# A change to a kernel

A Trainium2 kernel in raw Bass. Each change is traced through the code before it is run; then its result is given, and at the end why.

## The inputs

From the reference program:

~~~python
D_MODEL = 1024
BATCH = 1
SEQ = 1024
DEPTH = 1
CHUNK = 64
CONV_CH = D_MODEL // 2
CONV_WIDTH = 31
RET_HEADS = 8
RET_DV = (D_MODEL // 2) // RET_HEADS
RET_DK = RET_DV // 2
D_MIX = CONV_CH + RET_HEADS * RET_DV
N_MEM = 256
XATTN_HEADS = 4
XATTN_HEAD_DIM = D_MODEL // XATTN_HEADS
D_FF = 4 * D_MODEL
ROPE_BASE = 10000.0
EPS = 1e-6
IN_SPLITS = (CONV_CH, CONV_CH, RET_HEADS * RET_DK, RET_HEADS * RET_DK, RET_HEADS * RET_DV, RET_HEADS * RET_DV)
D_IN = sum(IN_SPLITS)
GRID_W = 64
CTX_LEN = 256
N_HEADS = 8
N_KV_HEADS = 2
HEAD_DIM = 64
GQA_GROUP = N_HEADS // N_KV_HEADS
ATT_WIDTH = N_HEADS * HEAD_DIM
KV_WIDTH = N_KV_HEADS * HEAD_DIM
CONV_WIDTH_2 = D_MODEL - ATT_WIDTH
CONV_GROUPS = 8
CONV_K = 3
WINDOW = 128
BLOCK = 128
ROPE_THETA = 10000.0
N_EXPERTS = 16
EC_CAPACITY_FACTOR = 2
D_EXPERT = 1024
IN_WIDTH = ATT_WIDTH + 2 * KV_WIDTH + 3 * CONV_WIDTH_2
_drawn_inputs = setup_inputs
def setup_inputs(seed=0):
    out = dict(first_inputs(seed))
    for name, value in second_inputs(seed + 1).items():
        if name != "x":
            out[name + "_2"] = value
    return out
def setup_inputs(seed=0):
    import zlib
    import numpy as np
    out = dict(_drawn_inputs(seed))
    spreads = {}
    factors = {'norm_mix_w': 2.868,
     'conv_b': 3.204,
     'conv_ln_w': 5.297,
     'conv_ln_b': 6.616,
     'ret_gn_w': 6.232,
     'norm_xattn_w': 8.0,
     'norm_mem_w': 8.0,
     'norm_mlp_w': 3.073,
     'ctx_2': 3.867,
     'b_ada_2': 4.615,
     'sink_2': 8.0,
     'g_ffn_2': 3.066}
    for name, (base, spread) in spreads.items():
        noise = np.random.default_rng([zlib.crc32(name.encode()), seed]).standard_normal(out[name].shape)
        drawn = base * np.exp(spread * noise) if base else spread * noise
        out[name] = __import__('jax').numpy.asarray(drawn.astype(out[name].dtype))
    for name, factor in factors.items():
        out[name] = (out[name] * factor).astype(out[name].dtype)
    return out
~~~

## The kernel

This version passes the check below. Parts that the changes do not touch are left out, as marked.

~~~python
from contextlib import ExitStack
import numpy as np
import concourse.bass as bass
from concourse import mybir
from concourse.alu_op_type import AluOpType as ALU
ACT = mybir.ActivationFunctionType
F32 = mybir.dt.float32
F32R = mybir.dt.float32r
BF16 = mybir.dt.bfloat16
I32 = mybir.dt.int32
U32 = mybir.dt.uint32
AX = mybir.AxisListType.X
P = 128
S = 1024
D = 1024
NT = S // P
# ... lines 17 to 20 left out
HR, DK, DV = 8, 32, 64
MEM = 256
XH, XD = 4, 256
# ... lines 24 to 32 left out
CI = 0
CO = CI + P
CF = CO + P
CM = CF + 16
CC2 = CM + 2 * P
# ... lines 38 to 49 stand in the diff
    c[:, CO:CO + P] = 1.0 / CC
    c[:, CF:CF + 16] = (10000.0 ** (-np.arange(16) / 16.0)).astype(np.float32)
    i = np.arange(P)
    c[:, CM:CM + P] = np.where(i[None, :] >= i[:, None], 0.0, BIG)
    c[:, CM + P:CM + 2 * P] = np.where(i[None, :] <= i[:, None], 0.0, BIG)
# ... lines 55 to 62 left out
    r = np.zeros((P, RPERS), np.float64)
    g = 1.0 - 2.0 ** (-5.0 - np.arange(HR))
    scale = DK ** -0.5
    for h in range(HR):
        m = g[h] ** np.abs(i[:, None] - i[None, :]) * ((i[:, None] // 64) <= (i[None, :] // 64))
        r[:, RM + h * P:RM + (h + 1) * P] = m * scale
        rows = slice(32 * (h % 4), 32 * (h % 4) + 32)
# ... lines 70 to 76 stand in the diff
          norm_xattn_w, norm_mem_w, xq_w, xkv_w, xo_w, norm_mlp_w, mlp_up_w, mlp_down_w, norm_f_w,
          c_2, ctx_2, c_ctx_2, w_ada_2, b_ada_2, g_mix_2, w_in_2, conv_w_2, sink_2, w_out_2, g_ffn_2,
          w_router_2, w_gate_2, w_up_2, w_down_2, g_final_2, consts, rconsts, out):
    mod_d = nc.dram_tensor("mod_rows", (2, 6 * D), F32, kind="Internal").ap()
# ... lines 81 to 84 left out
    K = 1024
    O_RAW, O_WH, O_WL = BASE, BASE + 16 * K, BASE + 32 * K
    O_AH, O_AL = BASE + 48 * K, BASE + 80 * K
    O_R = BASE + 112 * K
    O_S = O_R + 80 * K + 512
    O_T = O_S + 7 * K + 256
    def at(name, shape, dt, off):
        return nc.alloc_sbuf_tensor_at(name, shape, dt, offset=off)
# ... lines 93 to 106 left out
    VT = at("vectors_T", [P, 4, 37], F32, o); o += 608
# ... lines 108 to 119 left out
    YC = at("conv_out", [P, 4, S], F32, O_R + 16 * K + 512)
    QK = at("ret_qk", [P, NT, 512], F32, O_R + 32 * K + 512)
    V = at("ret_v", [P, NT, 512], F32, O_R + 48 * K + 512)
    G = at("ret_gate", [P, NT, 512], F32, O_R + 64 * K + 512)
    SQ = at("conv_squares", [P, 4, S], F32, O_R)
    CH = at("conv_hi", [P, 4, S], F32R, O_R + 16 * K + 512)
    CL = at("conv_lo", [P, 4, S], F32R, O_R)
# ... lines 127 to 129 left out
    CS1 = at("cos_sin", [P, 2, NT, 16], F32, o); o += 1024
    RT = at("rope_tmp", [P, 4, 256], F32, o); o += 4096
    o_state = o
    ANG = at("angle", [P, NT, 16], F32, o)
# ... lines 134 to 148 stand in the diff
    o = O_AL
    QKT = at("ret_qk_T", [P, 4, P], F32, o); o += 2048
    QBD = at("ret_q_heads", [P, 2, 4, P], F32, o); o += 4096
    QX = at("ret_q_decayed", [P, 2, 2, P], F32, o); o += 2048
    KZ = at("ret_k_decayed", [P, 2, 256], F32, o); o += 2048
    ST = at("ret_scores", [P, 8, P], F32, o); o += 4096
# ... lines 155 to 163 left out
    XM = at("x_max", [P, 16, 2], F32, O_R + 32 * K)
    XL = at("x_sum", [P, 16, 2], F32, O_R + 32 * K + 128)
    KX = at("x_k_T", [P, 8, MEM], F32, O_R + 32 * K + 512)
    VX = at("x_v", [P, 2, D], F32, O_R + 40 * K + 512)
    PX = at("x_probs", [P, 2, 512], F32, O_T)
# ... lines 169 to 226 left out
    BK = [PAIR[i // 2][:, 512 * (i % 2):512 * (i % 2 + 1)] for i in range(8)]
    with ExitStack() as stack:
        def sem(name):
            return stack.enter_context(nc.semaphore(name))
        w_raw = [sem("w_raw0"), sem("w_raw1")]
        w_hi, w_ready, w_used = sem("w_hi_made"), sem("w_ready"), sem("w_used")
        acc_ready, acc_act, acc_dve = sem("acc_ready"), sem("acc_free_act"), sem("acc_free_dve")
        nm_sd, nm_xn, nm_tp, nm_hi, nm_lo = (sem(s) for s in ("nm_sd", "nm_xn", "nm_tp", "nm_hi", "nm_lo"))
        nm_sq = sem("nm_sq")
        cst_in, x_in, vec_in, gain_in = sem("cst_in"), [sem(f"x_in{t}") for t in range(NT)], sem("vec_in"), sem("gain_in")
        dve_link, act_link, pool_link = sem("dve_link"), sem("act_link"), sem("pool_link")
        links = {"dve": 0, "act": 0, "pool": 0}
        def dlink(ins):
            links["dve"] += 1
            ins.then_inc(dve_link, 1)
            nc.vector.wait_ge(dve_link, links["dve"])
# ... lines 243 to 253 left out
        T_QK, T_V, T_G = plan(8, "d"), plan(8, "a"), plan(8, "a")
# ... lines 255 to 263 left out
        B_IN, B_WO, B_XQ, B_KV, B_XR, B_XO, B_ML = 0, 5, 7, 8, 12, 13, 15
# ... lines 265 to 267 left out
        for b_, n_ in ((B_IN, T_C + 8), (1, T_C + 16), (2, T_QK + 8), (3, T_V + 8), (4, T_G + 8), (B_WO, T_WO + 8),
                       (B_WO + 1, T_WO + 16), (B_KV, T_MK + 4), (B_KV + 1, T_MK + 8), (B_KV + 2, T_MV + 2),
# ... lines 270 to 282 left out
        def w_source(b, half):
            def cols(w, lo, n=512):
                return w[:, lo:lo + n].rearrange("(k p) n -> p k n", p=P)[:, 4 * half:4 * half + 4, :], n
            if b < 2:
                return [cols(w_in, CC * a + 256 * b, 256)[0] for a in range(2)], 512
            if b < B_WO:
                return cols(w_in, CC * b)
            if b < B_XQ:
                return cols(w_out, 512 * (b - B_WO))
# ... lines 292 to 300 left out
        def sp_load(b, half, src, width=512, when=None):
# ... lines 302 to 308 left out
        def split_hi(b, off=0, width=512):
            for j in range(4):
                half = j // 2
                if j % 2 == 0:
                    nc.scalar.wait_ge(w_raw[half], off * 16 + 16 * (b + 1) + 16 * min(b + 1, 2))
                if b >= 1 and j < 3:
                    nc.scalar.wait_ge(w_used, off * 3 + 3 * (b - 1) + j + 1)
                elif b >= 1:
                    nc.scalar.wait_ge(acc_ready, off * 12 + LAST[b - 1] + 1)
                nc.scalar.activation(WH[:, 2 * j:2 * j + 2, 0:width], raw[:, half, 2 * (j % 2):2 * (j % 2) + 2, 0:width],
                                     ACT.Copy).then_inc(w_hi, 1)
        def split_lo(b, off=0, width=512):
            for j in range(4):
                nc.vector.wait_ge(w_hi, off * 4 + 4 * b + j + 1)
                nc.vector.tensor_tensor(WL[:, 2 * j:2 * j + 2, 0:width],
                                        raw[:, j // 2, 2 * (j % 2):2 * (j % 2) + 2, 0:width],
                                        WH[:, 2 * j:2 * j + 2, 0:width], ALU.subtract).then_inc(w_ready, 1)
        def mm3(o_, lh, ll, rh, rl, start, stop):
            nc.tensor.matmul(o_, lh, rh, start=start, stop=False)
# ... lines 328 to 334 stand in the diff
            for t in range(lo, hi):
                n = n0 + t - lo
                if before:
                    before(t)
# ... lines 339 to 343 left out
                for k in range(8):
                    if t == lo and k % 2 == 0:
# ... lines 346 to 348 left out
                    if t == hi - 1 and k in (1, 3, 5):
# ... lines 350 to 353 left out
        def gemm_features(b, n0, before=None, after=None, off=0):
# ... lines 355 to 369 left out
        def norm_stats(i, src, junk=None):
            if i >= 2:
                nc.scalar.wait_ge(nm_tp, 2 * (i - 1))
            nc.scalar.activation(XN[:, i % 2, :] if junk is None else junk, src, ACT.Square,
                                 accum_out=SS[:, i:i + 1]).then_inc(nm_sq, 1)
            nc.scalar.wait_ge(nm_sq, i + 1)
            nc.scalar.activation(SD[:, i:i + 1], SS[:, i:i + 1], ACT.Sqrt, bias=EPSC[:, 0:1],
                                 scale=1.0 / D).then_inc(nm_sd, 1)
        def norm_rows(i, src, shift=None, gain=GAIN):
            nc.vector.wait_ge(nm_sd, i + 1)
            dlink(nc.vector.reciprocal(RS[:, i:i + 1], SD[:, i:i + 1]))
            r = nc.vector.scalar_tensor_tensor(out=XN[:, i % 2, :], in0=src, scalar=RS[:, i:i + 1], in1=gain[:, :],
                                               op0=ALU.mult, op1=ALU.mult)
            if shift is not None:
                dlink(r)
# ... lines 385 to 396 left out
        def norm_hi(i, dst):
            for hb in range(2):
                q = 2 * i + hb
                nc.scalar.wait_ge(nm_tp, q + 1)
                nc.scalar.activation(dst[:, 4 * hb:4 * hb + 4, :], BK[4 + q % 4][:, :].rearrange("p (c n) -> p c n", c=4),
                                     ACT.Copy).then_inc(nm_hi, 1)
        def norm_lo(i, hi, dst):
            for hb in range(2):
                q = 2 * i + hb
                nc.vector.wait_ge(nm_hi, q + 1)
                nc.vector.tensor_tensor(dst[:, 4 * hb:4 * hb + 4, :],
                                        BK[4 + q % 4][:, :].rearrange("p (c n) -> p c n", c=4),
                                        hi[:, 4 * hb:4 * hb + 4, :], ALU.subtract).then_inc(nm_lo, 1)
# ... lines 410 to 413 left out
        def plain_stats(j, src):
            if j >= 1:
                nc.scalar.wait_ge(pl_sd, j)
            nc.scalar.activation(JUNK[:, :], src, ACT.Square, accum_out=SS[:, 44 + j:45 + j]).then_inc(pl_sq, 1)
            nc.scalar.wait_ge(pl_sq, j + 1)
            nc.scalar.activation(SD[:, 44 + j:45 + j], SS[:, 44 + j:45 + j], ACT.Sqrt, bias=EPSC[:, 0:1],
                                 scale=1.0 / D).then_inc(pl_sd, 1)
        def plain_rows(j, rows):
            nc.vector.wait_ge(pl_sd, j + 1)
            dlink(nc.vector.reciprocal(RS[:, 44 + j:45 + j], SD[:, 44 + j:45 + j]))
            nc.vector.scalar_tensor_tensor(out=rows, in0=rows, scalar=RS[:, 44 + j:45 + j], in1=GF[:, :],
                                           op0=ALU.mult, op1=ALU.mult).then_inc(pl_x, 1)
        def residual_act(b, n0, ni, last=True):
            split_hi(b + 1)
            for t in range(NT):
                if t == 7 and last:
                    split_hi(b + 2)
# ... lines 431 to 435 left out
        def residual_dve(b, n0, ni, gain_count, loaded=None):
            for half in range(2):
                if half == 1:
                    nc.vector.wait_ge(gain_in, gain_count)
                for t in range(NT):
                    if t == 7:
                        split_lo(b + half + 1)
# ... lines 443 to 460 left out
        ada_in = [sem("ada_in0"), sem("ada_in1")]
        bias_in, mod_made, mod_out = sem("bias_in"), sem("mod_made"), [sem("mod_out0"), sem("mod_out1")]
        ada_n, ada_free, ada_acc = sem("ada_products"), sem("ada_piece_used"), sem("ada_acc")
        c_tp, c_silu = sem("c_transposed"), sem("c_silu")
        vt_sb = sem("vectors_ready")
        pad_done = sem("pad_done")
        trig = sem("trig_ready")
        conv_n = sem("conv_ops")
        ret_tp, ret_qx, ret_k, ret_kz = sem("ret_qk_T"), sem("ret_q_decayed"), sem("ret_k_copied"), sem("ret_kz")
        ret_s, ret_st, ret_y, ret_kv, ret_state = (sem(s) for s in ("ret_s", "ret_masked", "ret_y_sum", "ret_kv_sum", "ret_state_new"))
# ... lines 471 to 478 stand in the diff
            sem("xa_" + s) for s in ("scores", "max", "exp", "probs", "probs_T", "copied", "out", "hi", "lo"))
        u_sq, u_hi, u_lo = sem("hidden_squared"), sem("hidden_hi_made"), sem("hidden_lo_made")
        mod_in, gain_made = sem("mod_rows_in"), sem("gain_made")
        wr_in, gt2_in = sem("router_w_in"), sem("gate_row2_in")
        pl_sq, pl_sd, pl_x = sem("final_sum"), sem("final_rms"), sem("final_rows")
        x_saved = sem("x_saved")
        rt_tp, rt_cp, kz_zero = sem("rot_transposed"), sem("rot_copied"), sem("k_zeroed")
        u2_pad, c2_n, c2_hi, c2_lo = sem("short_conv_pad"), sem("short_conv_ops"), sem("short_conv_hi"), sem("short_conv_lo")
        at_s, at_m, at_e, at_t, at_c, at_o, at_on, at_ot, at_hi, at_lo = (
            sem("wa_" + s) for s in ("scores", "max", "exp", "probs_T", "copied", "out", "normed", "out_T", "hi", "lo"))
        h2_out, x3_out = [sem("h2_out0"), sem("h2_out1")], sem("x3_out")
        x3_new, rt_r, rt_m, rt_e, rt_a, rt_at, rt_ac = (
            sem("router_" + s) for s in ("x", "sum", "max", "exp", "aff", "aff_T", "aff_copied"))
        tk, tk_tp, tk_out = sem("topk"), sem("topk_T"), sem("topk_out")
        ew_in, ew_half = [sem(f"expert_w_in{i}") for i in range(6)], [sem(f"expert_w_half{i}") for i in range(3)]
        xs_in, y_out, y_free = sem("expert_rows_in"), sem("expert_out_stored"), sem("expert_out_free")
        ex_xl = sem("ex_rows_lo")
        W_SPLIT = 4 * (B_W2 + 2)
        ex_xt, ex_xc, ex_g, ex_sg, ex_u, ex_he, ex_ht, ex_hc, ex_d, ex_y, ex_gv = (
            sem("ex_" + s) for s in ("rows_T", "rows_copied", "gate", "silu", "up", "hidden", "hidden_T", "hidden_copied",
                                     "down", "out", "gate_col"))
        fin_out = sem("final_out")
        block = stack.enter_context(nc.Block())
        @block.sync
        def _(sp):
# ... lines 504 to 515 left out
            load_blocks(1, B_WO)
            load_blocks(B_WO, B_ML)
# ... lines 518 to 569 left out
        def _(pool):
# ... lines 571 to 580 left out
                pool.dma_start(POS[:, :], positions[0].rearrange("(t p) -> p t", p=P)).then_inc(vec_in, 16)
            row(SINK[:, :], sink_2[0], vec_in)
            for v in range(2):
                pool.dma_start(mod_d[v:v + 1, :], b_ada_2).then_inc(bias_in, 16)
# ... lines 585 to 592 stand in the diff
            row(GNW[:, :], ret_gn_w, ret_in)
# ... lines 594 to 605 stand in the diff
                    pool.wait_ge(ret_k, t + 2)
                    if t >= 2:
                        pool.wait_ge(ret_y, t)
                    pool.tensor_tensor(QX[:, (t + 1) % 2, :, :], QKT[:, 0:2, :],
# ... lines 610 to 622 stand in the diff
            row(GAIN[:, :], norm_mem_w, gain_in)
            pool.wait_ge(xa_lo, 16)
            row(GAIN[:, :], norm_mlp_w, gain_in)
            pool.wait_ge(nm_tp, 2 * N_B2)
# ... lines 627 to 711 left out
        def _(act):
            act.wait_ge(pad_done, 1)
            for t in range(NT):
# ... lines 715 to 718 left out
                if t == 4:
                    split_hi(0)
            norm_hi(N_MIX + 7, a_hi(7))
            act.wait_ge(c_tp, 1)
            act.activation(CS[:, :, :], BK[2][:, 0:16].rearrange("p (a k) -> p a k", a=2), ACT.Silu).then_inc(c_silu, 1)
            def sigmoid_half(i):
                c, part, h = CONV_ORDER[i]
                if part == "b":
                    act.wait_ge(acc_ready, T_C + i + 1)
                    act.activation(YC[:, c, h * 512:(h + 1) * 512], acc(T_C + i)[:, :], ACT.Sigmoid).then_inc(acc_act, 1)
            for i in range(7):
                sigmoid_half(i)
            split_hi(1)
# ... lines 732 to 735 left out
            split_hi(2)
            split_hi(3)
            for t in range(NT):
                if t == 7:
                    split_hi(4)
                act.wait_ge(acc_ready, T_V + t + 1)
                for h in range(HR):
                    c = slice(DV * h, DV * (h + 1))
                    i_ = act.activation(V[:, t, c], acc(T_V + t)[:, c], ACT.Copy, accum_out=VS[:, 0, h:h + 1])
                alink(i_)
                alink(act.activation(VS[:, 1, :], VS[:, 0, :], ACT.Copy, scale=-1.0 / DV))
                for h in range(HR):
                    c = slice(DV * h, DV * (h + 1))
                    i_ = act.activation(V[:, t, c], acc(T_V + t)[:, c], ACT.Identity, bias=VS[:, 1, h:h + 1])
                i_.then_inc(acc_act, 1)
            for t in range(NT):
                act.wait_ge(acc_ready, T_G + t + 1)
                act.activation(G[:, t, :], acc(T_G + t)[:, :], ACT.Silu).then_inc(acc_act, 1)
            def ret_copy(t):
                act.wait_ge(ret_tp, t + 1)
                if t >= 1:
                    act.wait_ge(ret_s, t)
                if t >= 2:
                    act.wait_ge(ret_qx, t - 1)
# ... lines 760 to 809 stand in the diff
            for m in range(2):
                norm_stats(N_MEM + m, MX[:, m, :])
            def query_copy(qb, m, n):
                h, c = m // 4, m % 4
                act.wait_ge(acc_ready, n + 1)
                act.activation(QT[:, 4 * qb + c, h * 512:(h + 1) * 512], acc(n), ACT.Copy).then_inc(acc_act, 1)
            for m in range(8):
                if m == 7:
                    split_hi(B_KV)
# ... lines 819 to 821 left out
            for kb in range(2):
                for c in range(4):
                    if c == 3:
                        split_hi(B_KV + kb + 1)
                    n = T_MK + 4 * kb + c
                    act.wait_ge(acc_ready, n + 1)
                    act.activation(KX[:, 4 * kb + c, :], acc(n)[:, 0:MEM], ACT.Copy).then_inc(acc_act, 1)
            for vb in range(2):
                for m in range(2):
                    if m == 1:
                        split_hi(B_KV + vb + 3)
                    n = T_MV + 2 * vb + m
                    act.wait_ge(acc_ready, n + 1)
                    act.activation(VX[:, m, 512 * vb:512 * (vb + 1)], acc(n), ACT.Copy).then_inc(acc_act, 1)
            for m in range(8):
                if m == 7:
                    split_hi(B_XO)
                query_copy(1, m, T_XR + m)
            for u in range(16 + 2):
                if u < 16:
# ... lines 842 to 844 left out
                    for h in range(2):
                        i_ = act.activation(PX[:, u % 2, 256 * h:256 * (h + 1)], BK[4 + u % 2][:, 256 * h:256 * (h + 1)], ACT.Exp,
                                            bias=XM[:, u, h:h + 1], scale=XD ** -0.5, accum_out=XL[:, u, h:h + 1])
                    i_.then_inc(xa_e, 1)
                if 1 <= u <= 16:
# ... lines 850 to 853 left out
                    act.activation(PT[:, w % 2, :, :], BK[6 + w % 2].rearrange("p (c n) -> p c n", c=4), ACT.Copy).then_inc(xa_pt, 1)
                if u >= 2:
# ... lines 856 to 858 left out
                    act.activation(AH[:, 4 * hp:4 * hp + 4, tok(t)], BK[w % 4].rearrange("p (c n) -> p c n", c=4),
                                   ACT.Copy).then_inc(xa_hi, 1)
            residual_act(B_XO, T_XO, N_MLP)
            def hidden_hi(m, f):
                h, c = m // 4, m % 4
                act.wait_ge(u_sq, f * 8 + m + 1)
                act.activation(UH[:, c, h * 512:(h + 1) * 512], UF[:, m % 2, :], ACT.Copy).then_inc(u_hi, 1)
            def mlp_block(f):
                for m in range(8):
                    if m == 7:
                        split_hi(B_ML + 1, off=2 * f)
# ... lines 870 to 875 left out
            def mod_copy(f, i, first=False):
# ... lines 877 to 879 left out
                act.activation(MODB[:, i, :], BK[6 + i][0:2, :], ACT.Copy).then_inc(mod_made, 1)
            def with_ada(f, first=False):
# ... lines 882 to 884 left out
                split_hi(B_ML + 2, off=2 * f)
            mlp_block(0)
            split_hi(B_ML + 2)
# ... lines 888 to 892 left out
            for t in range(NT + 2):
                if t < NT:
                    if t == NT - 1:
                        split_hi(B_I2)
# ... lines 897 to 908 left out
            def rot_copy(r):
                act.wait_ge(rt_tp, r + 1)
                ps = BK[4 + r % 4]
                if r < 8:
                    act.activation(QT2[:, :, tok(r)], ps.rearrange("p (c n) -> p c n", c=4), ACT.Copy).then_inc(rt_cp, 1)
                    return
                act.wait_ge(kz_zero, 2)
                i_ = tok(r - 8)
# ... lines 917 to 919 left out
                act.activation(KZ4[64:128, 1, i_], ps[64:128, P:2 * P], ACT.Copy).then_inc(rt_cp, 1)
# ... lines 921 to 928 left out
            for m in range(8):
# ... lines 930 to 935 left out
                act.activation(U2[:, c, 1 + h * 512:1 + (h + 1) * 512], acc(T_CG + m), ACT.Copy).then_inc(acc_act, 1)
# ... lines 937 to 939 left out
            for c in range(4):
                act.activation(AH[:, 4 + c, :], C2[:, c, :], ACT.Copy).then_inc(c2_hi, 1)
            for v in range(64 + 7):
                if v < 64:
# ... lines 944 to 950 left out
                    act.activation(ES2[:, v:v + 1], NM2[:, v:v + 1], ACT.Exp, bias=SINK[:, h:h + 1]).then_inc(at_e, 1)
                if v >= 6 and (v - 6) % 8 == 7:
                    t = (v - 6) // 8
                    act.wait_ge(at_ot, t + 1)
                    act.activation(AH[:, 0:4, tok(t)], BK[6 + t % 2].rearrange("p (c n) -> p c n", c=4), ACT.Copy).then_inc(at_hi, 1)
# ... lines 956 to 960 left out
            def router_copy(t):
                act.wait_ge(rt_at, t + 1)
                act.activation(AFT[:, tok(t)], BK[6 + t % 2][0:NE, P:2 * P], ACT.Copy).then_inc(rt_ac, 1)
            def h2_copy(t):
                for hb in range(2):
# ... lines 966 to 969 left out
                    act.activation(HTR[:, t % 2, 4 * hb:4 * hb + 4, :], BK[4 + q % 2].rearrange("p (c n) -> p c n", c=4),
                                   ACT.Copy).then_inc(nm_hi, 1)
# ... lines 972 to 985 left out
            def expert_w_hi(slot, e):
                act.wait_ge(ew_in[slot], 16 * e + 16)
                for j in range(2):
                    act.activation(EWH[slot][:, 2 * j:2 * j + 2, :], EW[slot][:, 2 * j:2 * j + 2, :], ACT.Copy).then_inc(w_hi, 1)
            def expert_rows_hi(e):
                act.wait_ge(ex_xt, e + 1)
                act.activation(XTH[:, :, :], PAIR[3][:, :].rearrange("p (c n) -> p c n", c=8), ACT.Copy).then_inc(ex_xc, 1)
# ... lines 993 to 1001 left out
            def expert_act(e, more=True, first=False):
# ... lines 1003 to 1005 left out
                act.activation(SG[:, :], PAIR[0][:, :], ACT.Silu).then_inc(ex_sg, 1)
# ... lines 1007 to 1013 left out
                act.activation(HTE[:, :, :], PAIR[3][:, :].rearrange("p (c n) -> p c n", c=8), ACT.Copy).then_inc(ex_hc, 1)
# ... lines 1015 to 1022 left out
        def _(dve):
# ... lines 1024 to 1034 left out
            dve.tensor_copy(VT[:, :, :], BK[3][:, 64:212].rearrange("p (c r) -> p c r", c=4)).then_inc(vt_sb, 1)
# ... lines 1036 to 1045 left out
            for n, (turn, back) in enumerate(((0.25, np.pi / 2), (0.0, 0.0))):
# ... lines 1047 to 1054 left out
                dlink(dve.tensor_scalar(a, a, float(back), None, ALU.add))
                dlink(dve.tensor_scalar(kk, a, float(1 / TWO_PI), MAGIC, ALU.mult, ALU.add))
                dlink(dve.tensor_scalar(kk, kk, MAGIC, None, ALU.subtract))
                dlink(dve.scalar_tensor_tensor(out=a, in0=kk, scalar=-TWO_PI, in1=a, op0=ALU.mult, op1=ALU.add))
                dlink(dve.tensor_scalar(a, a, 3.1415925, None, ALU.min))
                dlink(dve.tensor_scalar(a, a, -3.1415925, None, ALU.max))
            dve.tensor_copy(POSF[:, 0:1], POS[:, 0:1]).then_inc(trig, 1)
            dve.wait_ge(pad_done, 2)
            def gated_half(i):
                c, part, h = CONV_ORDER[i]
                if part == "a":
                    dve.wait_ge(acc_act, freed(T_C + i - 1)[1])
                    dve.wait_ge(acc_ready, T_C + i + 1)
                    dve.tensor_tensor(U[:, c, PADT + h * 512:PADT + (h + 1) * 512], acc(T_C + i)[:, :],
                                      YC[:, c, h * 512:(h + 1) * 512], ALU.mult).then_inc(acc_dve, 1)
            taps_done, last_tap, taps_n = [0] * 4, [0] * 4, [0, -1]
            def conv_taps(n, channels):
                for _ in range(n):
# ... lines 1073 to 1076 left out
                    w = VT[:, c, j:j + 1]
                    if j == 0:
                        i1 = max(i for i, (cc, part, h) in enumerate(CONV_ORDER) if cc == c and part == "a")
                        dve.wait_ge(acc_dve, freed(T_C + i1)[1])
                        i_ = dve.tensor_scalar(YC[:, c, :], src, w, VT[:, c, 31:32], ALU.mult, ALU.add)
                    else:
                        dve.wait_ge(conv_n, last_tap[c])
                        i_ = dve.scalar_tensor_tensor(out=YC[:, c, :], in0=src, scalar=w, in1=YC[:, c, :],
                                                      op0=ALU.mult, op1=ALU.add)
                    i_.then_inc(conv_n, 1)
# ... lines 1087 to 1090 left out
            def rope(t):
                dve.wait_ge(acc_ready, T_QK + t + 1)
                ps = acc(T_QK + t)[:, :].rearrange("p (h a f) -> p h a f", a=2, f=16)
                co = CS1[:, 0, t, :].unsqueeze(1).to_broadcast([P, 16, 16])
                si = CS1[:, 1, t, :].unsqueeze(1).to_broadcast([P, 16, 16])
# ... lines 1096 to 1101 left out
                dlink(dve.tensor_tensor(tmp[3], ps[:, :, 1, :], co, ALU.mult))
                q = QK[:, t, :].rearrange("p (h a f) -> p h a f", a=2, f=16)
                dve.tensor_tensor(q[:, :, 0, :], tmp[0], tmp[1], ALU.subtract)
# ... lines 1105 to 1108 left out
            split_lo(1)
# ... lines 1110 to 1117 left out
            split_lo(2)
            gated_half(15)
            dve.wait_ge(trig, 2)
            for t in range(NT):
                if t == 7:
                    split_lo(3)
# ... lines 1124 to 1127 left out
            split_lo(4)
            conv_taps(4 * TAPS - taps_n[0], [0, 1, 2, 3])
            dve.memset(STATE[:, :, :], 0.0).then_inc(ret_state, 1)
            dve.wait_ge(ret_in, 32)
# ... lines 1132 to 1137 left out
            def ret_mask(t):
# ... lines 1139 to 1141 left out
                for g in range(2):
                    i_ = dve.tensor_tensor(ST[:, 4 * g:4 * g + 4, :], BK[5 + g][:, :].rearrange("p (h n) -> p h n", h=4),
                                           RMK[:, 512 * g:512 * (g + 1)].rearrange("p (h n) -> p h n", h=4), ALU.mult)
                i_.then_inc(ret_st, 1)
            def ret_state_new(t):
                dve.wait_ge(ret_kv, t + 1)
                dlink(dve.tensor_tensor(TKV[:, :, :], BK[0][:, :].rearrange("p (g n) -> p g n", g=2),
                                        RC[:, 256:768].rearrange("p (g n) -> p g n", g=2), ALU.mult))
# ... lines 1150 to 1156 stand in the diff
                dve.wait_ge(ret_sq, t + 1)
                dve.tensor_reduce(YST[:, 1, :], YSQ[:, :].rearrange("p (h f) -> p h f", f=DV), AX, ALU.add).then_inc(ret_var, 1)
            def ret_scale(t):
                dve.wait_ge(ret_sd, t + 1)
                dlink(dve.reciprocal(YST[:, 3, :], YST[:, 2, :]))
                dve.wait_ge(ret_yg, t + 1)
                yd = YD[:, t % 2, :].rearrange("p (h f) -> p h f", f=DV)
                dve.tensor_tensor(yd, yd, YST[:, 3, :].unsqueeze(2).to_broadcast([P, 8, DV]), ALU.mult).then_inc(ret_yn, 1)
            def ret_c(t):
# ... lines 1166 to 1184 stand in the diff
                if t >= 1:
                    ret_var_sum(t - 1)
# ... lines 1187 to 1219 stand in the diff
            for m in range(2):
                norm_rows(N_MEM + m, MX[:, m, :])
            for m in range(2):
                norm_lo(N_MEM + m, MTH[:, :, tok(m)], MTL[:, :, tok(m)])
            for b in range(B_KV, B_XO + 1):
                split_lo(b)
            for u in range(16 + 3):
                if u < 16:
                    dve.wait_ge(xa_s, u + 1)
                    ps = BK[4 + u % 2].rearrange("p (h n) -> p h n", h=2)
                    dlink(dve.tensor_reduce(XM[:, u, :], ps, AX, ALU.max))
                    dve.tensor_scalar(XM[:, u, :], XM[:, u, :], -XD ** -0.5, None, ALU.mult).then_inc(xa_m, 1)
                if u >= 3:
# ... lines 1233 to 1235 left out
                    dve.tensor_tensor(AL[:, 4 * hp:4 * hp + 4, tok(t)], BK[w % 4].rearrange("p (c n) -> p c n", c=4),
                                      AH[:, 4 * hp:4 * hp + 4, tok(t)], ALU.subtract).then_inc(xa_lo, 1)
                if u < 16:
                    dve.wait_ge(xa_e, u + 1)
                    dlink(dve.reciprocal(XL[:, u, :], XL[:, u, :]))
                    for h in range(2):
                        pr = PX[:, u % 2, 256 * h:256 * (h + 1)]
                        i_ = dve.tensor_scalar(pr, pr, XL[:, u, h:h + 1], None, ALU.mult)
                    i_.then_inc(xa_p, 1)
            residual_dve(B_XO, T_XO, N_MLP, 64)
            ADA_AT = [1, 3, 5, 7]
            def hidden_lo(m, f):
                h, c = m // 4, m % 4
                dve.wait_ge(u_hi, f * 8 + m + 1)
                dve.tensor_tensor(UL[:, c, h * 512:(h + 1) * 512], UF[:, m % 2, :], UH[:, c, h * 512:(h + 1) * 512],
                                  ALU.subtract).then_inc(u_lo, 1)
            def ada_piece(f, i, both, first=False):
# ... lines 1253 to 1258 left out
                for k in (kk, kk + 1):
                    for v in vs:
# ... lines 1261 to 1263 left out
                        else:
                            dve.wait_ge(ada_n, done + (len(vs) * (k - 1) + v + 1))
                            ins = dve.scalar_tensor_tensor(out=sums, in0=w, scalar=CS[:, v, k:k + 1], in1=sums,
# ... lines 1267 to 1270 left out
            def mlp_block(f, after=None, both=None, first=False):
                for m in range(8):
                    if m == 7:
                        split_lo(B_ML + 1, off=2 * f)
# ... lines 1275 to 1281 left out
                for q in range(16):
                    if q == 15:
                        split_lo(B_ML + 2, off=2 * f)
# ... lines 1285 to 1369 left out
            for j in range(3):
                for c in range(4):
                    if j == 0:
                        i_ = dve.tensor_scalar(C2[:, c, :], U2[:, c, 0:S], VT[:, c, 34:35], None, ALU.mult)
                    else:
                        dve.wait_ge(c2_n, 4 * (j - 1) + c + 1)
                        i_ = dve.scalar_tensor_tensor(out=C2[:, c, :], in0=U2[:, c, j:j + S], scalar=VT[:, c, 34 + j:35 + j],
                                                      in1=C2[:, c, :], op0=ALU.mult, op1=ALU.add)
                    i_.then_inc(c2_n, 1)
# ... lines 1379 to 1386 left out
            for c in range(4):
                dve.wait_ge(c2_hi, c + 1)
                dve.tensor_tensor(AL[:, 4 + c, :], C2[:, c, :], AH[:, 4 + c, :], ALU.subtract).then_inc(c2_lo, 1)
            for v in range(64 + 7):
# ... lines 1391 to 1404 left out
                if v >= 4 and (v - 4) % 8 == 7:
# ... lines 1406 to 1413 left out
                    dve.tensor_tensor(OT[:, :].rearrange("p (h f) -> p h f", f=AD), BK[6 + t % 2].rearrange("p (h f) -> p h f", f=AD),
                                      ls.unsqueeze(2).to_broadcast([P, 8, AD]), ALU.mult).then_inc(at_on, 1)
                if v >= 6 and (v - 6) % 8 == 7:
                    t = (v - 6) // 8
                    dve.wait_ge(at_hi, t + 1)
                    dve.tensor_tensor(AL[:, 0:4, tok(t)], BK[6 + t % 2].rearrange("p (c n) -> p c n", c=4), AH[:, 0:4, tok(t)],
                                      ALU.subtract).then_inc(at_lo, 1)
# ... lines 1421 to 1434 left out
            for half in range(2):
                for t in range(NT + (4 if half else 0)):
                    if t < NT:
# ... lines 1438 to 1446 left out
                        i_ = dve.tensor_tensor(xs, xs, tmp, ALU.add)
                        if half == 1:
                            i_.then_inc(x3_new, 1)
# ... lines 1450 to 1486 left out
            def expert_w_lo(slot, e):
                for j in range(2):
                    c = slice(2 * j, 2 * j + 2)
                    dve.wait_ge(w_hi, 8 * e + (W_SPLIT + 2 * slot + j + 1))
                    dve.tensor_tensor(EWL[slot][:, c, :], EW[slot][:, c, :], EWH[slot][:, c, :], ALU.subtract).then_inc(w_ready, 1)
            def expert_rows_lo(e):
                dve.wait_ge(ex_xc, e + 1)
                dve.tensor_tensor(XTL[:, :, :], PAIR[3][:, :].rearrange("p (c n) -> p c n", c=8), XTH[:, :, :],
                                  ALU.subtract).then_inc(ex_xl, 1)
# ... lines 1496 to 1519 left out
        def _(pe):
# ... lines 1521 to 1553 left out
            def ret_T(t):
                if t == 0:
                    pe.wait_ge(acc_dve, freed(T_QK + 7)[1])
                else:
                    pe.wait_ge(ret_k, t)
                for n in range(4):
                    m = pe.transpose(BK[4][:, n * P:(n + 1) * P], QK[:, t, n * P:(n + 1) * P], IDN)
                m.then_inc(ret_tp, 1)
            def ret_scores(t):
                pe.wait_ge(ret_k, t + 1)
                if t >= 1:
                    pe.wait_ge(ret_st, t)
                for g in range(2):
                    m = pe.matmul(BK[5 + g][:, :], QKT[:, 2 + g, :], QBD[:, g, :, :].rearrange("p h n -> p (h n)"), start=True, stop=True)
                m.then_inc(ret_s, 1)
            def ret_keys(t):
                pe.wait_ge(ret_kz, t + 1)
                if t >= 1:
                    pe.wait_ge(ret_state, t + 1)
                for g in range(2):
                    m = pe.matmul(BK[0][:, 256 * g:256 * (g + 1)], KZ[:, t % 2, g * P:(g + 1) * P], V[:, t, 256 * g:256 * (g + 1)],
                                  start=(g == 0), stop=(g == 1), skip_group_check=True)
                m.then_inc(ret_kv, 1)
            def ret_sum(t):
                if t >= 1:
# ... lines 1579 to 1582 left out
                    for g in range(2):
                        pe.matmul(BK[7][:, 256 * g:256 * (g + 1)], QX[:, t % 2, g, :], STATE[:, g, :], start=(g == 0), stop=False,
                                  skip_group_check=True)
                pe.wait_ge(ret_st, t + 1)
                for h in range(HR):
                    m = pe.matmul(BK[7][:, DV * h:DV * (h + 1)], ST[:, h, :], V[:, t, DV * h:DV * (h + 1)],
                                  start=(t == 0 and h == 0), stop=(h == HR - 1), skip_group_check=True)
                m.then_inc(ret_y, 1)
            def ret_back(t):
                pe.wait_ge(ret_yn, t + 1)
                if t >= 1:
                    pe.wait_ge(ret_lo, t)
                for n in range(4):
                    m = pe.transpose(back_bank(t)[:, n * P:(n + 1) * P], YD[:, t % 2, n * P:(n + 1) * P], IDN)
                m.then_inc(ret_ty, 1)
            def ln_mean_sum(h):
                pe.wait_ge(conv_n, 4 * TAPS)
                for c in range(4):
# ... lines 1601 to 1608 stand in the diff
            gemm_tokens(4, T_G, after=lambda t: ret_T(0) if t == 6 else None)
# ... lines 1610 to 1628 stand in the diff
                def lo(k):
# ... lines 1630 to 1636 stand in the diff
                if m == 0:
                    pe.wait_ge(nm_lo, 2 * (N_XAT + 4))
                if m == 4:
                    pe.wait_ge(nm_lo, 2 * (N_XAT + 8))
            gemm_features(B_XQ, T_XQ, before=first_queries, after=lambda m: norm_transpose(N_XAT + 7 + m) if m < 3 else None)
# ... lines 1642 to 1657 left out
            for vb in range(2):
                gemm_tokens(B_KV + 2 + vb, T_MV + 2 * vb, hi=2, lhs=mem_lhs)
# ... lines 1660 to 1927 left out
~~~

## The check

Each version is built for the chip and then run in the instruction-level simulator with its race detector on. The run must end, and the outputs must be finite and agree with the reference within bounds. A version can fail by a data race, a semaphore race, a deadlock, NaN or inf, wrong values, a read of memory that it has not written, or a refusal by the build. The simulator fills memory that was never written with NaN and refuses most reads of bytes that still belong to an earlier tile. The race detector takes semaphore waits and drains, with what follows from them, as order. Queue order serves between TensorE's matmuls and transposes, except in the row-tile case below; on another engine it does not order a compute instruction's write after an earlier compute instruction's read, whatever the distance. It also counts as data races, when nothing orders them, two engines on one PSUM bank and 32-partition quadrant, reads included; two matmuls from different row tiles of one tiling mode into one bank and quadrant; and two Pool instructions in which different Q7 cores both read or both write the same 16 partitions, the cores being counted from each operand's start partition. A wait on an engine's compute instruction covers its earlier compute instructions. Most reads of SBUF or PSUM bytes last written under another tensor's name are refused, padding included.

## Change 1, to the kernel above

~~~diff
--- before.py
+++ after.py
@@ -38,12 +38,12 @@
 CSEL = CC2 + 2 * NT * 32
 CPERS = CSEL + 8
 RM = 0
-RZ = RM + HR * P
-RG = RZ + HR
+RG = RM + HR * P
 RQ = RG + 2
 RX = RQ + 4
 RB = RX + 2 * P
-RPERS = RB + 2 * 4 * DV
+RZ = RB + 2 * 4 * DV
+RPERS = RZ + HR * DK
 def shape_constants():
     c = np.zeros((P, CPERS), np.float32)
     c[:, CI:CI + P] = np.eye(P)
@@ -70,7 +70,7 @@
         r[rows, RX + (h // 4) * P:RX + (h // 4 + 1) * P] = scale * g[h] ** (i + 1.0)
         r[rows, RB + h * DV:RB + (h + 1) * DV] = 1.0
         r[rows, RQ + h % 4] = 1.0
-        r[:, RZ + h] = g[h] ** (P - 1.0 - i)
+        r[:, RZ + DK * h:RZ + DK * (h + 1)] = (g[h] ** (P - 1.0 - i))[:, None]
         r[rows, RG + h // 4] = g[h] ** P
     return c, r.astype(np.float32)
 def build(nc, x, mem, positions, norm_mix_w, w_in, conv_w, conv_b, conv_ln_w, conv_ln_b, ret_gn_w, w_out,
@@ -134,15 +134,15 @@
     ANK = at("angle_turns", [P, 2, NT, 16], F32, o + 512)
     RMK = at("ret_mask", [P, HR * P], F32, O_T + 1088)
     STATE = at("ret_state", [P, 2, 256], F32, o_state)
-    RZG = at("ret_zeta", [P, HR + 6], F32, o_state + 2048)
+    RGQ = at("ret_columns", [P, 6], F32, o_state + 2048)
     VS = at("ret_v_mean", [P, 2, 8], F32, o_state + 2048 + 64)
+    YST = at("ret_stats", [P, 4, 8], F32, o_state + 2048 + 128)
     VEC = at("vector_rows", [37, 512], F32, O_T + 1088)
     C8 = at("c_rows", [16, P], F32, O_T + 32 * 2 + 512)
     o = O_AH
     RC = at("ret_consts", [P, RPERS - RX], F32, o); o += (RPERS - RX) * 4
     GNW = at("ret_gn_row", [P, 512], F32, o); o += 2048
     YSQ = at("ret_squares", [P, 512], F32, o); o += 2048
-    YST = at("ret_stats", [P, 4, 8], F32, o); o += 128
     SDL = at("conv_ln_rstd", [P, S], F32, o); o += 4096
     YD = at("ret_y", [P, 2, 512], F32, o); o += 4096
     assert o <= O_AH + 16 * K
@@ -328,7 +328,7 @@
             nc.tensor.matmul(o_, lh, rl, start=False, stop=False)
             return nc.tensor.matmul(o_, ll, rh, start=False, stop=stop)
         def back_bank(t):
-            return BK[1] if t < NT - 1 else BK[5]
+            return BK[1] if t < 6 else BK[t - 1]
         def tok(t):
             return slice(t * P, (t + 1) * P)
         def gemm_tokens(b, n0, lo=0, hi=NT, before=None, after=None, lhs=None, rhs_cols=(0, 512), lhs_k=None):
@@ -471,8 +471,8 @@
         ret_yg, ret_sq, ret_var, ret_sd, ret_yn, ret_ty, ret_hi, ret_lo = (
             sem(s) for s in ("ret_y_gated", "ret_sq", "ret_var", "ret_sd", "ret_yn", "ret_ty", "ret_hi", "ret_lo"))
         ret_gg, ret_in = sem("ret_gate_gained"), sem("ret_consts_in")
-        ln_mean, ln_d, ln_sq, ln_var, ln_sd, ln_yn, ln_silu, ln_hi, ln_lo = (
-            sem("ln_" + s) for s in ("mean", "d", "sq", "var", "sd", "yn", "silu", "hi", "lo"))
+        ln_mean, ln_d, ln_sq, ln_var, ln_sd, ln_rstd, ln_yn, ln_silu, ln_hi, ln_lo = (
+            sem("ln_" + s) for s in ("mean", "d", "sq", "var", "sd", "rstd", "yn", "silu", "hi", "lo"))
         x2_in = [sem(f"x_again{t}") for t in range(NT)]
         rows_in = sem("mem_and_ctx_rows_in")
         xa_s, xa_m, xa_e, xa_p, xa_t, xa_pt, xa_o, xa_hi, xa_lo = (
@@ -585,8 +585,8 @@
             pool.memset(EPSC[:, :], EPS).then_inc(pad_done, 1)
             pool.memset(U[:, :, 0:PADT], 0.0).then_inc(pad_done, 1)
             pool.wait_ge(acc_dve, freed(T_QK + 7)[1])
-            pool.dma_start(RMK[:, :], rconsts[:, 0:RZ]).then_inc(ret_in, 16)
-            pool.dma_start(RZG[:, :], rconsts[:, RZ:RX]).then_inc(ret_in, 16)
+            pool.dma_start(RMK[:, :], rconsts[:, 0:RG]).then_inc(ret_in, 16)
+            pool.dma_start(RGQ[:, :], rconsts[:, RG:RX]).then_inc(ret_in, 16)
             pool.wait_ge(ret_in, 32)
             pool.wait_ge(acc_ready, T_G + 8)
             pool.dma_start(RC[:, :], rconsts[:, RX:RPERS]).then_inc(ret_in, 16)
@@ -594,12 +594,16 @@
             def k_decayed(t):
                 if t >= 2:
                     pool.wait_ge(ret_kv, t - 1)
-                pool.tensor_tensor(KZ[:, t % 2, :].rearrange("p (h f) -> p h f", f=DK),
-                                   QK[:, t, 256:512].rearrange("p (h f) -> p h f", f=DK),
-                                   RZG[:, 0:8].unsqueeze(2).to_broadcast([P, 8, DK]), ALU.mult).then_inc(ret_kz, 1)
+                pool.tensor_tensor(KZ[:, t % 2, :], QK[:, t, 256:512], RC[:, 768:1024], ALU.mult).then_inc(ret_kz, 1)
+            def ln_scale(h):
+                pool.wait_ge(ln_rstd, h + 1)
+                for c in range(4):
+                    y = YC[:, c, 512 * h:512 * (h + 1)]
+                    i_ = pool.tensor_tensor(y, y, SDL[:, 512 * h:512 * (h + 1)], ALU.mult)
+                i_.then_inc(ln_yn, 1)
+            pool.wait_ge(ret_in, 64)
             k_decayed(0)
             k_decayed(1)
-            pool.wait_ge(ret_in, 64)
             for t in range(NT):
                 pool.tensor_tensor(G[:, t, :], G[:, t, :], GNW[:, :], ALU.mult).then_inc(ret_gg, 1)
                 if t + 1 < NT:
@@ -610,13 +614,15 @@
                                        RC[:, 0:256].rearrange("p (g n) -> p g n", g=2), ALU.mult).then_inc(ret_qx, 1)
                 if t + 2 < NT - 1:
                     k_decayed(t + 2)
+                if t in (4, 5):
+                    ln_scale(t - 4)
             pool.wait_ge(ret_yg, 8)
             pool.wait_ge(ret_y, 8)
             for t in range(NT):
                 pool.dma_start(X[:, t, :], x[0, tok(t), :]).then_inc(x2_in[t], 16)
-            pool.wait_ge(ln_yn, 4)
+            pool.wait_ge(ln_yn, 2)
             row(GAIN[:, :], norm_xattn_w, gain_in)
-            pool.wait_ge(ln_lo, 4)
+            pool.wait_ge(ln_lo, 2)
             for m in range(2):
                 pool.dma_start(MX[:, m, :], mem[0, tok(m), :]).then_inc(rows_in, 16)
             pool.wait_ge(nm_xn, N_MEM)
@@ -760,50 +766,46 @@
                 act.activation(QKT[:, :, :], BK[4][:, :].rearrange("p (g n) -> p g n", g=4), ACT.Copy)
                 for g in range(2):
                     for r in range(4):
-                        i_ = act.activation(QBD[:, g, r, :], BK[4][:, g * P:(g + 1) * P], ACT.Copy, scale=RZG[:, 10 + r:11 + r])
+                        i_ = act.activation(QBD[:, g, r, :], BK[4][:, g * P:(g + 1) * P], ACT.Copy, scale=RGQ[:, 2 + r:3 + r])
                 i_.then_inc(ret_k, 1)
             def ret_hi_copy(t):
                 act.wait_ge(ret_ty, t + 1)
                 act.activation(AH[:, 4:8, tok(t)], back_bank(t)[:, :].rearrange("p (c n) -> p c n", c=4), ACT.Copy).then_inc(ret_hi, 1)
-            def ln_square(c):
-                act.wait_ge(ln_d, 2 * c + 2)
-                act.activation(SQ[:, c, :], YC[:, c, :], ACT.Square).then_inc(ln_sq, 1)
+            def half(tile, h):
+                return tile[:, :, 512 * h:512 * (h + 1)]
+            def ln_square(h):
+                act.wait_ge(ln_d, h + 1)
+                act.activation(half(SQ, h), half(YC, h), ACT.Square).then_inc(ln_sq, 1)
             def ln_sqrt(h):
                 act.wait_ge(ln_var, h + 1)
                 act.activation(SDL[:, h * 512:(h + 1) * 512], BK[2 + h][:, :], ACT.Sqrt, bias=EPSC[:, 0:1]).then_inc(ln_sd, 1)
-            def ln_out(c):
-                act.wait_ge(ln_yn, c + 1)
-                act.activation(SQ[:, c, :], YC[:, c, :], ACT.Silu, scale=VT[:, c, 32:33], bias=VT[:, c, 33:34]).then_inc(ln_silu, 1)
-                act.wait_ge(ln_silu, c + 1)
-                act.activation(CH[:, c, :], SQ[:, c, :], ACT.Copy).then_inc(ln_hi, 1)
-            act.wait_ge(ret_in, 32)
+            def ln_out(h):
+                act.wait_ge(ln_yn, h + 1)
+                for c in range(4):
+                    i_ = act.activation(SQ[:, c, 512 * h:512 * (h + 1)], YC[:, c, 512 * h:512 * (h + 1)], ACT.Silu,
+                                        scale=VT[:, c, 32:33], bias=VT[:, c, 33:34])
+                i_.then_inc(ln_silu, 1)
+                act.wait_ge(ln_silu, h + 1)
+                act.activation(half(CH, h), half(SQ, h), ACT.Copy).then_inc(ln_hi, 1)
             ret_copy(0)
             for t in range(NT):
+                if t >= 2:
+                    ret_hi_copy(t - 2)
                 if t + 1 < NT:
                     ret_copy(t + 1)
+                if t == 0:
+                    split_hi(B_WO)
                 act.wait_ge(ret_y, t + 1)
                 act.activation(YSQ[:, :], BK[7][:, :], ACT.Square).then_inc(ret_sq, 1)
-                if t == 1:
-                    ln_square(0)
-                    ln_square(1)
-                if t == 2:
-                    ln_square(2)
-                    ln_square(3)
-                if t == 4:
-                    ln_sqrt(0)
-                    ln_sqrt(1)
-                if t == 5:
-                    split_hi(B_WO)
-                if t == 6:
-                    ln_out(0)
-                    ln_out(1)
-                if t == 7:
-                    ln_out(2)
-                    ln_out(3)
+                if t in (1, 2):
+                    ln_square(t - 1)
+                if t in (5, 6):
+                    ln_out(t - 5)
                 act.wait_ge(ret_var, t + 1)
                 act.activation(YST[:, 2, :], YST[:, 1, :], ACT.Sqrt, bias=EPSC[:, 0:1], scale=1.0 / DV).then_inc(ret_sd, 1)
-                if t >= 1:
-                    ret_hi_copy(t - 1)
+                if t in (3, 4):
+                    ln_sqrt(t - 3)
+            ret_hi_copy(6)
             ret_hi_copy(7)
             residual_act(B_WO, T_WO, N_XAT)
             act.wait_ge(rows_in, 32)
@@ -1150,7 +1152,7 @@
                 if t >= 1:
                     dve.wait_ge(ret_y, t + 1)
                 for g in range(2):
-                    i_ = dve.scalar_tensor_tensor(out=STATE[:, g, :], in0=STATE[:, g, :], scalar=RZG[:, 8 + g:9 + g],
+                    i_ = dve.scalar_tensor_tensor(out=STATE[:, g, :], in0=STATE[:, g, :], scalar=RGQ[:, g:g + 1],
                                                   in1=TKV[:, g, :], op0=ALU.mult, op1=ALU.add)
                 i_.then_inc(ret_state, 1)
             def ret_var_sum(t):
@@ -1166,19 +1168,18 @@
                 dve.wait_ge(ret_hi, t + 1)
                 dve.tensor_tensor(AL[:, 4:8, tok(t)], back_bank(t)[:, :].rearrange("p (c n) -> p c n", c=4),
                                   AH[:, 4:8, tok(t)], ALU.subtract).then_inc(ret_lo, 1)
-            def ln_center(c):
-                for h in range(2):
-                    dve.wait_ge(ln_mean, h + 1)
-                    y = YC[:, c, h * 512:(h + 1) * 512]
-                    dve.tensor_tensor(y, y, BK[2 + h][:, :], ALU.subtract).then_inc(ln_d, 1)
+            def half(tile, h):
+                return tile[:, :, 512 * h:512 * (h + 1)]
+            def ln_center(h):
+                dve.wait_ge(ln_mean, h + 1)
+                dve.tensor_tensor(half(YC, h), half(YC, h), BK[2 + h][:, :].unsqueeze(1).to_broadcast([P, 4, 512]),
+                                  ALU.subtract).then_inc(ln_d, 1)
             def ln_recip(h):
                 dve.wait_ge(ln_sd, h + 1)
-                return dve.reciprocal(SDL[:, h * 512:(h + 1) * 512], SDL[:, h * 512:(h + 1) * 512])
-            def ln_scale(c):
-                dve.tensor_tensor(YC[:, c, :], YC[:, c, :], SDL[:, :], ALU.mult).then_inc(ln_yn, 1)
-            def ln_low(c):
-                dve.wait_ge(ln_hi, c + 1)
-                dve.tensor_tensor(CL[:, c, :], SQ[:, c, :], CH[:, c, :], ALU.subtract).then_inc(ln_lo, 1)
+                dve.reciprocal(SDL[:, h * 512:(h + 1) * 512], SDL[:, h * 512:(h + 1) * 512]).then_inc(ln_rstd, 1)
+            def ln_low(h):
+                dve.wait_ge(ln_hi, h + 1)
+                dve.tensor_tensor(half(CL, h), half(SQ, h), half(CH, h), ALU.subtract).then_inc(ln_lo, 1)
             dve.wait_ge(ret_in, 64)
             for t in range(NT):
                 ret_mask(t)
@@ -1187,33 +1188,20 @@
                     ret_scale(t - 1)
                 if t + 1 < NT:
                     ret_state_new(t)
+                if t == 0:
+                    split_lo(B_WO)
                 ret_gate(t)
                 if t >= 2:
                     ret_c(t - 2)
-                if t == 1:
-                    ln_center(0)
-                    ln_center(1)
-                if t == 2:
-                    ln_center(2)
-                    ln_center(3)
-                    dve.wait_ge(ln_d, 8)
-                if t == 5:
-                    ln_recip(0)
-                    dlink(ln_recip(1))
-                    ln_scale(0)
-                    ln_scale(1)
-                if t == 6:
-                    ln_scale(2)
-                    ln_scale(3)
-                    split_lo(B_WO)
-                if t == 7:
-                    ln_low(0)
-                    ln_low(1)
+                if t in (0, 1):
+                    ln_center(t)
+                if t in (4, 5):
+                    ln_recip(t - 4)
+                if t in (6, 7):
+                    ln_low(t - 6)
             ret_var_sum(7)
             ret_scale(7)
             ret_c(6)
-            ln_low(2)
-            ln_low(3)
             ret_c(7)
             residual_dve(B_WO, T_WO, N_XAT, 32, x2_in)
             dve.wait_ge(gain_in, 48)
@@ -1601,8 +1589,8 @@
                     m = pe.matmul(BK[2 + h][:, :], ONESM, YC[:, c, h * 512:(h + 1) * 512], start=(c == 0), stop=(c == 3))
                 m.then_inc(ln_mean, 1)
             def ln_var_sum(h):
-                pe.wait_ge(ln_d, 8)
-                pe.wait_ge(ln_sq, 4)
+                pe.wait_ge(ln_d, h + 1)
+                pe.wait_ge(ln_sq, h + 1)
                 for c in range(4):
                     m = pe.matmul(BK[2 + h][:, :], ONESM, SQ[:, c, h * 512:(h + 1) * 512], start=(c == 0), stop=(c == 3))
                 m.then_inc(ln_var, 1)
@@ -1610,19 +1598,22 @@
             pe.wait_ge(acc_act, freed(T_G + 7)[1])
             for t in range(NT):
                 ret_scores(t)
+                if t >= 2:
+                    ret_back(t - 2)
+                if t == 0:
+                    ret_T(1)
+                    ln_mean_sum(0)
                 if t + 1 < NT:
                     ret_keys(t)
-                if t + 1 < NT:
+                if 1 <= t < NT - 1:
                     ret_T(t + 1)
                 if t == 0:
-                    ln_mean_sum(0)
                     ln_mean_sum(1)
                 ret_sum(t)
-                if t in (3, 4):
-                    ln_var_sum(t - 3)
-                if t >= 1:
-                    ret_back(t - 1)
-            pe.wait_ge(ln_lo, 4)
+                if t in (2, 3):
+                    ln_var_sum(t - 2)
+            pe.wait_ge(ret_st, 8)
+            ret_back(6)
             def mixed_lhs(t):
                 def hi(k):
                     return (CH if k < 4 else AH)[:, k, tok(t)]
@@ -1630,7 +1621,8 @@
                     return (CL if k < 4 else AL)[:, k, tok(t)]
                 return hi, lo
             def before_mixed(t):
-                pe.wait_ge(ret_lo, t + 1 if t != 1 else 7)
+                pe.wait_ge(ret_lo, t + 1 if t != 1 else 6)
+                pe.wait_ge(ln_lo, t // 4 + 1)
             gemm_tokens(B_WO, T_WO, lhs_k=mixed_lhs, before=before_mixed, after=lambda t: ret_back(7) if t == 0 else None)
             gemm_tokens(B_WO + 1, T_WO + 8, lhs_k=mixed_lhs, after=lambda t: norm_transpose(N_XAT + t - 1) if t >= 1 else None)
             def first_queries(m):
~~~

### Trace

1. The diff, in order.
 - Constants: RZ moves behind RB and widens to HR*DK = 256 columns. RG=1024, RQ=1026, RX=1030, RB=1286, RZ=1798, RPERS=2054.
 - SBUF: RZG (14 columns) becomes RGQ (6 columns). YST leaves the O_AH block for o_state+2176. RC grows to 1024 columns.
 - `back_bank`: BK[1] for t<6, BK[5] for 6, BK[6] for 7.
 - Semaphores: `ln_rstd` added; the `ln_*` counts become two halves instead of four channels.
 - Pool: DMA sources change, `k_decayed` reads RC, `ln_scale` moves here from Vector, and the `ret_in` 64 wait comes earlier.
 - Act: `act.wait_ge(ret_in, 32)` is deleted, halves replace channels, `split_hi(B_WO)` moves to t=0, and `ret_hi_copy` lags by two.
 - Vector: halves, `split_lo(B_WO)` at t=0, and the scalar is now in RGQ.
 - PE: `ret_back` lags by two, `ret_T(1)` comes earlier, variance sums move to t=2,3, and the WO gemm waits change.

2. Layout. RC starts at RX, so 0:256 is RX, 256:768 is RB and 768:1024 is RZ. `RC[:, 768:1024]` therefore holds the widened zeta. RGQ columns 0,1 are RG and 2..5 are RQ, matching `RGQ[:, g:g + 1]` and `RGQ[:, 2 + r:3 + r]`. The numpy store of a [P,1] column into [P,32] broadcasts.

3. Space. RC 4096, GNW 2048, YSQ 2048, SDL 4096 and YD 4096 total 16384, and `assert o <= O_AH + 16 * K` holds with equality. AH chunks 4..7 start at byte 16384. YST spans o_state+2176..2304, after VS at 2112..2176. If CS1 starts at O_S, that ends at 1024+4096+2304 = 7424 = 7K+256, exactly O_T. The starting `o` is left out. YST is written by the variance reduce before any read.

4. Is RGQ in place when Act first reads it?
 Writer: `pool.dma_start(RGQ[:, :], rconsts[:, RG:RX]).then_inc(ret_in, 16)`, issued after `acc_dve` reaches `freed(T_QK + 7)[1]`. Pool itself then waits `ret_in` 32.
 Reader: `ret_copy(0)` runs eight activations into QBD with `scale=RGQ[:, 2 + r:3 + r]`. Its waits at t=0 are only `act.wait_ge(ret_tp, t + 1)`. The removed line `act.wait_ge(ret_in, 32)` stood directly before this call.

5. Does another chain supply that order?
 - `ret_tp` 1 comes from PE `ret_T(0)`, issued after token tile 6 of the T_G gemm, whose own wait is `pe.wait_ge(acc_dve, freed(T_QK + 7)[1])`. That is the same event that lets Pool start the DMA, so it precedes the transfer and says nothing of its completion.
 - PE needs block 4's low weights. Vector's `split_lo(4)` stands before `conv_taps(...)` and before `dve.wait_ge(ret_in, 32)`, so it carries no knowledge of `ret_in`.
 - T_V and T_G are planned "a", so their banks are freed by Act.
 - Act's V and G loops wait `acc_ready`, from PE. These loops run in print up to `ret_copy`, with no `ret_in` wait.
 - Pool, after its `ret_in` wait, waits `acc_ready` T_G+8. Its next increments, `ret_kz` and `ret_gg`, are not awaited by PE or Act before `ret_copy(0)`.
 So no printed path runs from the DMA's completion to this read. Parts of the gemm helper and PE's preamble are left out.
 The Trainium skill's DMA engines page says the completion semaphore is the ordering a kernel author has, and that only the full increment means the data has landed. A long gemm between issue and use makes the values likely right, but is not order. `ret_copy(1)` also waits `ret_s` 1, which needs only `ret_k` 1. By `ret_copy(2)`, `ret_qx` 1 brings in Pool's earlier wait. The suspicion stands for the first two trips.

6. Other removed or moved waits. `k_decayed(0)` reads RC after Pool's `ret_in` 64. Vector's `ret_mask` and RGQ reads follow `dve.wait_ge(ret_in, 64)`. These close.

7. LN chain, half 0. PE `ln_mean_sum(0)` at t=0, Vector `ln_center(0)` (ln_d 1), Act `ln_square(0)` at t=1 (ln_sq 1), PE variance at t=2, Act `ln_sqrt(0)` at t=3, Vector `ln_recip(0)` at t=4, Pool `ln_scale(0)` at t=4, Act `ln_out(0)` at t=5, Vector `ln_low(0)` at t=6. Half 1 is one step later. The removed `dlink` on the reciprocal is replaced by `pool.wait_ge(ln_rstd, h + 1)`. Pool's operands are YC and SDL, both SBUF and on the same partitions, so the instruction is legal.

8. Deadlock around Pool t=4. Pool waits on Vector's end of t=4. Vector's `ret_gate(4)` needs G tile 4, multiplied earlier in that Pool trip. QX(5) and KZ(6) are also issued before `ln_scale(0)`, so PE t=5 can run. Pool t=5 needs Act `ret_copy(6)`, which precedes `ln_out(0)` in Act t=5. No cycle appears.

9. `ret_back` lag. PE trip t needs `ret_yn` t-1, from Vector trip t-1, which needs Act's root of trip t-2. It needs `ret_lo` t-2 (for t≥3), from Vector's `ret_c(t-3)` in trip t-1, which needs `ret_hi_copy(t-3)` at the start of Act trip t-1. This moves forward.

10. Banks. `ret_back(6)` writes BK[5] after `pe.wait_ge(ret_st, 8)`, so `ret_mask(7)` has read BK[5] and BK[6]. `ret_back(7)` writes BK[6] under that wait too. BK[1] holds results 0..5 and `before_mixed(1)` waits `ret_lo` 6. `ln_lo` 1 at mixed t=0 follows `ln_out(0)` on Act, which comes after `ln_sqrt(1)`'s read of BK[3]; a wait on an engine's compute instruction covers its earlier compute instructions. BK[0]'s last read, in `ret_state_new(6)`, precedes `ln_low(0)` on Vector. `before_mixed(4)` waits `ln_lo` 2. These close.

11. Weighing. The arithmetic, layout, banks and progress close where printed. The first fault met is on RGQ: a DMA write and a ScalarE read of the same SBUF bytes, with the ordering wait deleted and no printed chain replacing it. The detector judges order by waits, so it should report this even if the bytes land in time. A data race is forecast; the remaining doubt is a wait in a left-out line.

Verdict before the run: it fails with a data race (chance of passing: 13 in 100).

### Result

The version failed with a data race.

~~~text
RaceCondition: Single-core race (core 0)
READ(ret_columns_85) without proper synchronization with prior op WRITE(ret_columns_85) that updates ret_consts_in to 32, but this READ only waited on ret_consts_in >= 0. The prior op is SDMA packets on SWDGE queue 0 (qPoolDynamic) engines 0,1,2,3,4,5,6,7,8,9,10,11,12,13,14,15 (#13 on engine 0).
Prior Instruction I-408 :  PL DMACopy out=[dt.float32@ret_columns_85_set:[[6, 128], [1, 6]]] in=[dt.float32@in_rconsts_set+1024:[[2054, 128], [1, 6]]] queue=qPoolDynamic mode=Copy oob_is_err=True cce_op=AluOpType.bypass single_packet=False ant_dge_precooked=False  update:S[ret_consts_in]+=16
Current Instruction I-1188 : ACT Activation out=[dt.float32@ret_q_heads_96_set:[[1024, 128], [1, 128]]] in=[dt.float32@banks45_set:[[1024, 128], [1, 128]], 0, dt.float32@ret_columns_85_set+2:[[6, 128], [1, 1]], 0] func=ActivationFunctionType.Copy 
~~~

## Trying a fix

Steps 4 and 5 found it. The message ties I-408, the DMA of `RGQ` (`ret_columns`) that brings `ret_consts_in` to 32, to I-1188, a `QBD` activation that waited for 0. The deleted `act.wait_ge(ret_in, 32)` must return before `ret_copy(0)`.

~~~diff
--- before.py
+++ after.py
@@ -788,4 +788,5 @@
                 act.wait_ge(ln_silu, h + 1)
                 act.activation(half(CH, h), half(SQ, h), ACT.Copy).then_inc(ln_hi, 1)
+            act.wait_ge(ret_in, 32)
             ret_copy(0)
             for t in range(NT):
~~~

The first two `ret_in` DMAs total exactly 32, so the wait covers all of `RGQ` for every later Act trip. Pool issues the other two only after its own wait for 32, so their increments cannot race with it. Neither early DMA needs Act's retention loop, so no deadlock follows. The remaining risk is a hidden second fault: the moved `YST`, or `GAIN` and `MX` loads whose waits changed, with addresses left out. A pass is likely. Chance of passing: 83 in 100.

The patched version failed with a data race.

~~~text
RaceCondition: Single-core race (core 0)
WRITE(mem_rows_103) without proper synchronization with prior op READ(ret_stats_87) which is Activation instruction #318, but this WRITE is only synchronized with Activation instructions through #317. The current op is SDMA packets on SWDGE queue 0 (qPoolDynamic) engines 0,1,2,3,4,5,6,7,8,9,10,11,12,13,14,15 (#26 on engine 0).
Prior Instruction I-1355 : ACT Activation wait:S[ret_var]>=8 out=[dt.float32@ret_stats_87_set+16:[[32, 128], [1, 8]]] in=[dt.float32@ret_stats_87_set+8:[[32, 128], [1, 8]], dt.float32@eps_col_68_set:[[1, 128], [1, 1]], 0.015625, 0] func=ActivationFunctionType.Sqrt  update:S[ret_sd]++1
[cut]
~~~

### A second try, on top of the first

The first fault is gone; one that it hid now shows. The current op, the DMA into `MX` (`mem_rows`), overwrites bytes of `YST` (`ret_stats`). Its order reaches Activation #317; #318 is the root whose wait is `ret_var` 8, so that of trip 7. The message is cut. The change moved `YST` to `o_state + 2048 + 128`, under `MX`. It also put the last `ln_low` inside Vector's trip 7, so `ln_lo` 2 comes before `ret_var_sum(7)` and `ret_scale(7)`; formerly `ln_lo` 4 followed both. `ln_out(1)` stands in Act's trip 6. Pool's wait thus leaves the last use of `YST` open. `ret_yn` 8 ends `ret_scale(7)`, after `ret_sd` 8, and covers that root and Vector's accesses. A wait before `MX` keeps the new layout.

~~~diff
--- before.py
+++ after.py
@@ -624,4 +624,5 @@
             row(GAIN[:, :], norm_xattn_w, gain_in)
             pool.wait_ge(ln_lo, 2)
+            pool.wait_ge(ret_yn, 8)
             for m in range(2):
                 pool.dma_start(MX[:, m, :], mem[0, tok(m), :]).then_inc(rows_in, 16)
~~~

`ret_scale` increments `ret_yn` once per tile, so 8 is reachable and is the last. Pool has by then issued the gate products, the `X` loads and the first `GAIN` row, so Vector needs nothing that stands behind this wait, and no cycle appears. Every `YST` access then precedes the `MX` load. The remaining risk is another overlap or a later fault in left-out lines, since the run stopped at this load. A pass is likely. Chance of passing: 85 in 100.

The patched version passed the check.

The second try's run confirms both waits together; the run before it had already got past the `RGQ` fault. The patched version was not run on a chip. Both waits cure real gaps. `ret_yn` 8 marks Vector's last read of `YST`, so no later event is waited for than needed. The `GAIN` row that the second try calls the first is `norm_xattn_w`, the second by count, since Vector awaits `gain_in` 32 for it; nothing rests on that. Placing `YST` clear of `MX` would be another place to mend, but addresses are left out.

## Why change 1 failed

For the columns, the deciding rule is on the Trainium skill's DMA engines page: data has landed only when the full completion increment has arrived. The old kernel kept it with the same wait, over RZG. A chip is therefore exposed to stale scale columns too, though the long gemm between issue and read makes a wrong value unlikely (not run).

The second fault turns on reuse of memory: a transfer may overwrite a tile's bytes only when it is ordered after the tile's last use, on every engine that touches it. Before the change the wait before the MX loads came from a Vector instruction behind the last `ret_scale`, and that alone was enough. The statistics also lay in the O_AH block; whether MX reaches it rests on left-out lines. The change moved them and loosened the wait at once: a count that still means "layer norm finished" no longer means that the last `ret_scale` has run.

The trace in hindsight. The forecast of a data race was right, and steps 4 and 5 decided it. The result settles step 5's doubt about left-out gemm lines: nothing there ordered the read.

Step 7 is false in "Half 1 is one step later" for the mean: PE runs `ln_mean_sum(1)` at t=0 as well, and only the later links are one trip behind; nothing in the verdict rests on it.

The trace missed the second fault. Step 3 placed YST after VS and checked its first write, but not which later tile takes its bytes. Step 6 did not examine the wait before the MX loads, so step 11's claim for the layout where printed does not cover this reuse. MX's place is in left-out lines, so the overlap could not be read from the print; the first try's run showed it. That the new `ln_lo` 2 comes before `ret_scale(7)` could be read.

Step 3's start of `o` and step 5's helper rested on left-out lines.

To carry over. When a change deletes an engine's wait for a transfer, list every operand filled by it that this engine, or one ordered only through it, reads afterwards, and check that some remaining wait, its own or one reached through other engines, follows the transfer's full completion increment, not merely the event that let it be issued. When it moves a tile or renumbers a count, check also that whatever overwrites those bytes is ordered after the tile's last use on every engine.
